# A change to a kernel

A Trainium2 kernel in raw Bass. Each change is traced through the code before it is run; then its result is given, and at the end why.

## The inputs

From the reference program:

~~~python
D_MODEL = 1024
BATCH = 1
SEQ = 1024
DEPTH = 1
N_MEM = 256
D_MIX = D_MODEL
D_RNN = D_MIX // 2
RNN_HEADS = 8
RNN_HEAD_DIM = D_RNN // RNN_HEADS
CONV_WIDTH = 4
LRU_C = 8.0
D_POOL = D_MIX // 4
POOL_WINDOWS = (2, 4, 8, 16)
POOL_GROUPS = len(POOL_WINDOWS)
POOL_GROUP_DIM = D_POOL // POOL_GROUPS
MAX_WINDOW = max(POOL_WINDOWS)
D_XATTN = D_MIX // 4
XATTN_HEADS = 4
XATTN_HEAD_DIM = D_XATTN // XATTN_HEADS
D_IN = 2 * D_RNN + D_POOL + D_XATTN
N_EXPERTS = 32
TOP_K = 4
D_FF = D_MODEL
SWIGLU_ALPHA = 1.702
SWIGLU_LIMIT = 7.0
MOE_BLOCK = 128
RMS_EPS = 1e-6
kernel_name = "hymba_rglru_pool_memxattn_moe"
_drawn_inputs = setup_inputs
def setup_inputs(seed: int = 0) -> dict:
    key = jax.random.key(seed)
    ks = jax.random.split(key, 24)
    f32 = jnp.float32
    L = DEPTH
    def nrm(k, shape, scale):
        return jax.random.normal(k, shape, f32) * scale
    a_c = jax.random.uniform(ks[9], (L, D_RNN), f32, 0.9, 0.999)
    a0 = a_c ** (1.0 / LRU_C)
    lru_lambda = jnp.log(a0) - jnp.log1p(-a0)
    return {
        "x": nrm(ks[0], (BATCH, SEQ, D_MODEL), 1.0),
        "mem": nrm(ks[1], (BATCH, N_MEM, D_MODEL), 1.0),
        "norm_mix_g": 1.0 + nrm(ks[2], (L, D_MODEL), 0.02),
        "w_in": nrm(ks[3], (L, D_MODEL, D_IN), D_MODEL ** -0.5),
        "conv_w": nrm(ks[4], (L, CONV_WIDTH, D_RNN), CONV_WIDTH ** -0.5),
        "conv_b": nrm(ks[5], (L, D_RNN), 0.01),
        "w_rg_a": nrm(ks[6], (L, RNN_HEADS, RNN_HEAD_DIM, RNN_HEAD_DIM), RNN_HEAD_DIM ** -0.5),
        "b_rg_a": nrm(ks[7], (L, D_RNN), 0.01),
        "w_rg_i": nrm(ks[8], (L, RNN_HEADS, RNN_HEAD_DIM, RNN_HEAD_DIM), RNN_HEAD_DIM ** -0.5),
        "b_rg_i": nrm(ks[10], (L, D_RNN), 0.01),
        "lru_lambda": lru_lambda,
        "w_pool": nrm(ks[11], (L, POOL_GROUPS, POOL_GROUP_DIM, POOL_GROUP_DIM), POOL_GROUP_DIM ** -0.5),
        "pool_scale": 1.0 + nrm(ks[12], (L, D_POOL), 0.1),
        "mem_norm_g": 1.0 + nrm(ks[13], (L, D_MODEL), 0.02),
        "w_mem_kv": nrm(ks[14], (L, D_MODEL, 2 * D_XATTN), D_MODEL ** -0.5),
        "w_out": nrm(ks[15], (L, D_MIX, D_MODEL), D_MIX ** -0.5),
        "norm_ffn_g": 1.0 + nrm(ks[16], (L, D_MODEL), 0.02),
        "w_router": nrm(ks[17], (L, D_MODEL, N_EXPERTS), D_MODEL ** -0.5),
        "b_router": nrm(ks[18], (L, N_EXPERTS), 0.01),
        "w_gu": nrm(ks[19], (L, N_EXPERTS, D_MODEL, 2 * D_FF), D_MODEL ** -0.5),
        "b_gu": nrm(ks[20], (L, N_EXPERTS, 2 * D_FF), 0.01),
        "w_down": nrm(ks[21], (L, N_EXPERTS, D_FF, D_MODEL), D_FF ** -0.5),
        "b_down": nrm(ks[22], (L, N_EXPERTS, D_MODEL), 0.01),
        "final_norm_g": 1.0 + nrm(ks[23], (D_MODEL,), 0.02),
    }
def setup_inputs(seed=0):
    import zlib
    import numpy as np
    out = dict(_drawn_inputs(seed))
    spreads = {}
    factors = {'b_rg_a': 52.001,
     'b_rg_i': 31.595,
     'mem_norm_g': 4.605,
     'b_gu': 8.0,
     'b_down': 8.0,
     'final_norm_g': 8.448,
     'b_router': 2.97}
    for name, (base, spread) in spreads.items():
        noise = np.random.default_rng([zlib.crc32(name.encode()), seed]).standard_normal(out[name].shape)
        drawn = base * np.exp(spread * noise) if base else spread * noise
        out[name] = __import__('jax').numpy.asarray(drawn.astype(out[name].dtype))
    for name, factor in factors.items():
        out[name] = (out[name] * factor).astype(out[name].dtype)
    return out
~~~

## The kernel

This version passes the check below. Parts that the changes do not touch are left out, as marked.

~~~python
import concourse.bass as bass
import numpy as np
from concourse import mybir
from contextlib import ExitStack
F32 = mybir.dt.float32
F32R = mybir.dt.float32r
I32 = mybir.dt.int32
U32 = mybir.dt.uint32
ALU = mybir.AluOpType
ACT = mybir.ActivationFunctionType
AX = mybir.AxisListType
P = 128
SEQ, D = 1024, 1024
TT, KT = SEQ // P, D // P
HALF = 512
N_MEM = 256
MT = N_MEM // P
D_RNN, D_POOL, D_XATTN = 512, 256, 256
D_IN = 2 * D_RNN + D_POOL + D_XATTN
RT, PT_ = D_RNN // P, D_POOL // P
CONV = 4
POOL_WINDOWS = (2, 4, 8, 16)
PAD = max(POOL_WINDOWS)
HEADS, HD = 4, 64
E, TOPK = 32, 4
FF = D
EPS = 1e-6
LRU_C = 8.0
SWIGLU_ALPHA, SWIGLU_LIMIT = 1.702, 7.0
UNIT = 256
TAIL = P // 2
CAP = SEQ
UNITS_PER_E = CAP // UNIT
DUMP = P
ROWS = SEQ + DUMP
# ... lines 36 to 43 stand in the diff
    eng.wait_ge(sem, value)
    eng.sem_inc(held, 1)
def ring_value(item, slots):
    return 16 * (item // slots + 1)
def mixer_phase(nc, dram, scratch, shared):
    ctx = ExitStack()
    with ctx:
        start = {"raw": shared["raw_start"]}
        def sb(name, shape, dt=F32):
            tensor = ctx.enter_context(nc.sbuf_tensor(name, shape, dt))
            start[name] = nc.sbuf_base - int(np.prod(shape[1:])) * 4
            return tensor
        def split_in(name, shape, of, byte=0):
            return nc.alloc_sbuf_tensor_at(name, shape, F32R, offset=start[of] + byte)
        def sem(name):
            return ctx.enter_context(nc.semaphore(name))
        raw, utab, ps = shared["raw"], shared["utab"], shared["ps"]
        def bank(i, n=1):
# ... lines 62 to 68 stand in the diff
        w_in_split = [split_in(f"w_in_split{i}", [P, 2, KT, P], "mixedT", (RT + 2 * i) * SEQ * 4) for i in range(2)]
        region_c = sb("region_c", [P, 3 * (PAD + SEQ) + 4 * SEQ])
        def c_tile(i):
            if i < 3:
                return region_c[:, i * (PAD + SEQ):(i + 1) * (PAD + SEQ)]
            o = 3 * (PAD + SEQ) + (i - 3) * SEQ
            return region_c[:, o:o + SEQ]
        u_pad, r_pad, i_pad = c_tile(0), c_tile(1), c_tile(2)
        uc, a_t, m_t, g_t = c_tile(3), c_tile(4), c_tile(5), c_tile(6)
        x2 = [c_tile(0)[:, 0:D], c_tile(1)[:, 0:D]]
        h2 = [c_tile(2)[:, 0:D], c_tile(3)]
        h2T = [c_tile(4).rearrange("p (k t) -> p k t", k=KT), c_tile(5).rearrange("p (k t) -> p k t", k=KT)]
        g2_row = c_tile(6)
        region_d = sb("region_d", [P, KT * 2 * D_XATTN + KT * N_MEM])
        w_kv_sb = region_d[:, 0:KT * 2 * D_XATTN].rearrange("p (k n) -> p k n", k=KT)
        memnT = region_d[:, KT * 2 * D_XATTN:].rearrange("p (k m) -> p k m", k=KT)
        prob = region_d[:, 0:2 * D].rearrange("p (b h m) -> p b h m", b=2, h=HEADS)
        probT = region_d[:, 2 * D:4 * D].rearrange("p (b h c t) -> p b h c t", b=2, h=HEADS, c=MT)
        qT = region_d[:, 4 * D:4 * D + 2 * SEQ].rearrange("p (c t) -> p c t", c=2)
        mixed_hi = [split_in(f"mixed_hi{i}", [P, KT, P], "w_in_sb", i * D * 4) for i in range(2)]
        mixed_lo = [split_in("mixed_lo0", [P, KT, P], "w_in_sb", 2 * D * 4), split_in("mixed_lo1", [P, KT, P], "region_d")]
        kT = sb("kT", [P, 2, N_MEM])
        v_sb = sb("v_sb", [P, MT, D_XATTN])
        ident = sb("ident", [P, P])
        lower = sb("lower", [P, P])
        ones = sb("ones", [P, P])
        blockdiag = sb("blockdiag", [P, 10, P])
        vrows = sb("vrows", [64, P])
        vec = sb("vec", [P, V_N])
        small = sb("small", [P, 64])
        lam = sb("lam", [P, 8, RT])
        inv_w = sb("inv_w", [P, PT_, PAD])
        iota_e = sb("iota_e", [P, E])
        iota_p = sb("iota_p", [P, 1])
        tokid = sb("tokid", [P, TT], I32)
        empty = a_t[:, 0:2 * UNIT].bitcast(I32).rearrange("p (s w) -> p s w", w=2)
        w_r_sb = sb("w_r_sb", [P, KT, E])
        b_r_row = sb("b_r_row", [P, E])
        logits = sb("logits", [P, E])
        top8 = sb("top8", [P, 8])
        idx8 = sb("idx8", [P, 8], U32)
        idxf = sb("idxf", [P, TOPK])
        onehot = sb("onehot", [P, TOPK, E])
        picked = sb("picked", [P, TOPK, E])
        mask = sb("mask", [P, E])
        run = sb("run", [P, E])
        slotm = sb("slotm", [P, E])
        slotf = sb("slotf", [P, TOPK])
        sloti = sb("sloti", [P, TT, TOPK], I32)
        entry = sb("entry", [P, TT, TOPK, 2], I32)
        gexp = sb("gexp", [P, TOPK])
        cnt = sb("cnt", [P, 8, E])
        ucol = sb("ucol", [P, 12])
        mx = sb("mx", [P, 4, HEADS])
        ss, ms, sd, rs = (small[:, i * 10:(i + 1) * 10] for i in range(4))
        ss2, ms2, sd2, rs2 = (small[:, 40 + i * 2:42 + i * 2] for i in range(4))
        rows_in = [sem(f"rows_in{i}") for i in range(7)]
        w_in_in = [sem(f"w_in_in{i}") for i in range(3)]
        vrows_in, bd_in, kv_in, wout_in, router_in = (sem(n) for n in ("vrows_in", "bd_in", "kv_in", "wout_in", "router_in"))
        gain_in = sem("gain_in_ffn")
        consts, bd_zero, zero_set, zero_out, table_set = (sem(n) for n in ("consts", "bd_zero", "zero_set", "zero_out", "table_set"))
        vecT_ready, vec_done, lam_abs, lam_exp, lam_done, inv_done = (sem(n) for n in ("vecT_ready", "vec_done", "lam_abs", "lam_exp", "lam_done", "inv_done"))
        ss_done, ms_done, sd_done, xn_done, xT_ready, xT_done = (sem(n) for n in ("ss_done", "ms_done", "sd_done", "xn_done", "xT_ready", "xT_done"))
        proj_ready, kv_ready, kv_done = (sem(n) for n in ("proj_ready", "kv_ready", "kv_done"))
        u_done, pu_done, conv_done, gates_ready, sig_done, tanh_done, neg_done, mult_done, gelu_done, rnn_done = (
            sem(n) for n in ("u_done", "pu_done", "conv_done", "gates_ready", "sig_done", "tanh_done", "neg_done", "mult_done", "gelu_done", "rnn_done"))
        pads_zero, d_done, pool_ready, pool_done, q_done = (sem(n) for n in ("pads_zero", "d_done", "pool_ready", "pool_done", "q_done"))
        s_ready, nmax_done, exp_done, prob_done, pT_ready, pT_done, o_ready, o_done = (
            sem(n) for n in ("s_ready", "nmax_done", "exp_done", "prob_done", "pT_ready", "pT_done", "o_ready", "o_done"))
        out_ready, x2_done, ss2_done, ms2_done, sd2_done, h2_done, h2T_ready, h2T_done = (
            sem(n) for n in ("out_ready", "x2_done", "ss2_done", "ms2_done", "sd2_done", "h2_done", "h2T_ready", "h2T_done"))
        stored = [sem("stored0"), sem("stored1")]
        logits_ready, logits_done, top_done, gexp_done, mask_done, rank_ready, slot_done, scattered = (
            sem(n) for n in ("logits_ready", "logits_done", "top_done", "gexp_done", "mask_done", "rank_ready", "slot_done", "scattered"))
        ucol_done, utab_ready = sem("ucol_done"), sem("utab_ready")
        x_hi_done, w_in_scaled, w_in_hi_done, w_in_lo_done = (sem(n) for n in ("x_hi_done", "w_in_scaled", "w_in_hi_done", "w_in_lo_done"))
        w_out_hi_done, w_out_lo_done, mixed_hi_done, mixed_lo_done = (
            sem(n) for n in ("w_out_hi_done", "w_out_lo_done", "mixed_hi_done", "mixed_lo_done"))
        dve_step, pool_step = sem("dve_step"), sem("pool_step")
        NORMED = TT + MT
# ... lines 149 to 160 left out
        def _(sp):
# ... lines 162 to 190 left out
            sp.dma_start(landing, dram["w_out"][0].rearrange("(k p) n -> p k n", p=P)).then_inc(wout_in, 16)
# ... lines 192 to 201 left out
            for j in range(RAW):
# ... lines 203 to 208 left out
        def _(pool):
# ... lines 210 to 249 left out
            pool.iota(empty[:, :, 0].rearrange("p (b s) -> p b s", b=2), [[0, 2], [1, P]], base=SEQ,
# ... lines 251 to 253 left out
            pool.dma_start(scratch["acc"][SEQ:ROWS, :], r_pad[:, 0:D]).then_inc(zero_out, 16)
            pool.dma_start(scratch["h2"][SEQ:ROWS, :], r_pad[:, 0:D]).then_inc(zero_out, 16)
# ... lines 256 to 272 left out
        def _(act):
# ... lines 274 to 311 left out
            def u_evac(c):
                if c:
                    act.wait_ge(conv_done, c)
                for h in range(2):
                    act.wait_ge(proj_ready, 4 * c + h + 1)
                    nc.scalar.activation(u_pad[:, PAD + h * HALF:PAD + (h + 1) * HALF], bank(2 * ((2 * c) % 2) + h)[:, 0, :],
# ... lines 318 to 320 left out
            for c in range(RT):
# ... lines 322 to 324 left out
                for h in range(2):
                    act.wait_ge(proj_ready, 4 * c + 2 + h + 1)
                    nc.scalar.activation(g_t[:, h * HALF:(h + 1) * HALF], bank(2 + h)[:, 0, :],
# ... lines 328 to 336 left out
                r_f, i_f = r_pad[:, 0:SEQ], i_pad[:, 0:SEQ]
# ... lines 338 to 347 left out
            for j in range(PT_):
# ... lines 349 to 354 left out
                for h in range(2):
                    act.wait_ge(proj_ready, 2 * n + h + 1)
                    nc.scalar.activation(u_pad[:, PAD + h * HALF:PAD + (h + 1) * HALF], bank(2 * (n % 2) + h)[:, 0, :],
                                         ACT.Copy).then_inc(pu_done, 1)
            for j in range(2):
                n = 2 * RT + PT_ + j
                for h in range(2):
                    act.wait_ge(proj_ready, 2 * n + h + 1)
                    nc.scalar.activation(qT[:, j, h * HALF:(h + 1) * HALF], bank(2 * (n % 2) + h)[:, 0, :],
# ... lines 364 to 385 left out
            def w_out_hi(k):
                act.wait_ge(wout_in, 16)
                nc.scalar.activation(hi_part[:, k, :], landing[:, k, :], ACT.Copy).then_inc(w_out_hi_done, 1)
# ... lines 389 to 434 left out
        def _(dve):
# ... lines 436 to 467 left out
            def w_out_lo(k):
                dve.wait_ge(w_out_hi_done, k + 1)
                V.tensor_tensor(lo_part[:, k, :], landing[:, k, :], hi_part[:, k, :].bitcast(F32), ALU.subtract)\
# ... lines 471 to 513 left out
            r_f, i_f = r_pad[:, 0:SEQ], i_pad[:, 0:SEQ]
            def conv(c):
                dve.wait_ge(u_done, 2 * c + 2)
                tap = [vec[:, V_CONVW + w * RT + c:V_CONVW + w * RT + c + 1] for w in range(CONV)]
                link(V.tensor_scalar(uc, u_pad[:, PAD:PAD + SEQ], tap[CONV - 1], vec[:, V_CONVB + c:V_CONVB + c + 1],
                                     ALU.mult, ALU.add))
                for w in range(CONV - 1):
                    ins = V.scalar_tensor_tensor(uc, u_pad[:, U0 + w:U0 + w + SEQ], tap[w], uc, ALU.mult, ALU.add)
# ... lines 522 to 551 left out
            for j in range(PT_):
                w_in_lo(2 * RT + 2 + j)
                dve.wait_ge(pu_done, 2 * j + 2)
                W = PAD + SEQ
# ... lines 556 to 680 left out
        def _(pe):
# ... lines 682 to 694 left out
            def project(n):
                pe.wait_ge(w_in_lo_done, n + 1)
                w_hi, w_lo = (w_in_split[n % 2][:, i, :, :] for i in range(2))
                for h in range(2):
# ... lines 699 to 708 left out
                    acc, cols = bank(2 * (n % 2) + h)[:, 0, :], slice(h * HALF, (h + 1) * HALF)
# ... lines 710 to 726 left out
            def gates(c):
# ... lines 728 to 733 left out
                for g in range(2):
                    for h in range(2):
                        last = T.matmul(bank(4 + 2 * g + h)[:, 0, :], blockdiag[:, g * RT + c, :],
                                        uc[:, h * HALF:(h + 1) * HALF], start=True, stop=True)
# ... lines 738 to 744 left out
            def pool_map(j):
# ... lines 746 to 748 left out
                for h in range(2):
                    last = T.matmul(bank(4 + 2 * j + h)[:, 0, :], blockdiag[:, 2 * RT + j, :],
                                    m_t[:, h * HALF:(h + 1) * HALF], start=True, stop=True)
# ... lines 752 to 805 left out
            def out_project(t):
# ... lines 807 to 811 left out
                for k in range(KT):
# ... lines 813 to 815 left out
                    for h in range(2):
                        acc, cols = bank(2 * (t % 2) + h)[:, 0, :], slice(h * HALF, (h + 1) * HALF)
# ... lines 818 to 852 left out
def load_half(sp, dram, shared, expert, j):
    at = bass.ds(expert, 1) if not isinstance(expert, int) else slice(expert, expert + 1)
    c, h = j // 2, j % 2
    ks = slice(h * HALFK, (h + 1) * HALFK)
    slot, signal = shared["raw"][:, j % RAW, :, :], shared["raw_in"][j % RAW]
# ... lines 858 to 863 left out
    else:
        w = dram["w_down"][0, at].rearrange("a (k p) n -> p (a k) n", p=P)
        lo = (c - GU_CH) * HALF
        for g in range(2):
            part = slice(h * HALFK + g * HALFK // 2, h * HALFK + (g + 1) * HALFK // 2)
            sp.dma_start(slot[:, g * HALFK // 2:(g + 1) * HALFK // 2, :], w[:, part, lo:lo + HALF]).then_inc(signal, 16)
def expert_phase(nc, dram, scratch, shared):
    ctx = ExitStack()
    with ctx:
        def sb(name, shape, dt=F32):
            return ctx.enter_context(nc.sbuf_tensor(name, shape, dt))
        def sem(name):
            return ctx.enter_context(nc.semaphore(name))
        raw, utab, ps, raw_in = shared["raw"], shared["utab"], shared["ps"], shared["raw_in"]
        w_hi = sb("w_hi", [P, SPLIT, HALFK, HALF], F32R)
        w_lo = sb("w_lo", [P, SPLIT, HALFK, HALF], F32R)
# ... lines 880 to 885 left out
        gu = sb("gu", [P, 2, 2, HALF])
        sg = sb("sg", [P, 2, 2, HALF // 2])
# ... lines 888 to 908 left out
        def unit_value(eng, row, u, top):
            return eng.value_load(utab[0:1, bass.ds(u + row * P, 1)], min_val=0, max_val=top)
        def n_units(eng):
            return eng.value_load(utab[0:1, 3 * P:3 * P + 1], min_val=1, max_val=E + TOPK * SEQ // UNIT)
        @block.sync
        def _(sp):
            n = n_units(sp)
            with sp.Fori(0, n) as u:
                expert = unit_value(sp, 0, u, E - 1)
                after = unit_value(sp, 0, u + 1, E - 1)
                for j in range(RAW, RAW + 2 * CH):
                    hold(sp, lo_done, 2 * CH * u + j - RAW + 1, held["sp"])
# ... lines 921 to 926 left out
        def _(pool):
# ... lines 928 to 958 left out
            load_list(next_list, unit_value(pool, 1, 0, E * CAP - UNIT), next_in)
# ... lines 960 to 965 left out
            gather(unit_value(pool, 2, 0, 2))
            pool.dma_start(y[0:1, :, :].rearrange("p b n -> p (b n)"), dram["b_gu"][0, bass.ds(unit_value(pool, 0, 0, E - 1), 1)])\
                .then_inc(b_gu_in, 16)
            pool.wait_ge(x_in, 32)
            for i in range(2):
                pool.dma_start(stand_in[:, :], scratch["table"][0:1, :]).then_inc(added, 16)
                pool.wait_ge(added, 16 * (i + 1))
            pool.wait_ge(b_gu_in, 16)
            gate_up_bias_spread(y)
            with pool.Fori(0, n) as u:
                expert = unit_value(pool, 0, u, E - 1)
                expert_next = unit_value(pool, 0, u + 1, E - 1)
                row0 = unit_value(pool, 1, u, E * CAP - UNIT)
                row0_next = unit_value(pool, 1, u + 1, E * CAP - UNIT)
                two = unit_value(pool, 2, u, 2)
                two_next = unit_value(pool, 2, u + 1, 2)
                for c in range(GU_CH):
                    par = c % 2
                    hold(pool, sig_done, 2 * (GU_CH * u + c + 1), held["pool"])
                    def swiglu(nb, c=c, par=par):
                        gate, up = gu[:, par, 0:nb, 0:Q], gu[:, par, 0:nb, Q:2 * Q]
                        G.tensor_tensor(gate, gate, sg[:, par, 0:nb, :], ALU.mult).then_inc(pool_step, 1)
                        pool.wait_ge(pool_step, GU_CH * u + c + 2)
                        G.tensor_tensor(up, up, gate, ALU.mult).then_inc(h_done, 1)
                    with pool.If(two > 0):
                        swiglu(2)
                    with pool.Else():
                        swiglu(1)
                    if c == 0:
                        hold(pool, x_in, 32 * (u + 1), held["pool"])
                        load_list(next_list, row0_next, next_in)
                        hold(pool, added, 32 * u + 32, held["pool"])
                        load_list(this_list, row0, this_in)
                        pool.dma_start(y[0:1, 0, :], dram["b_down"][0, bass.ds(expert, 1)]).then_inc(b_dn_in, 16)
                    if c == 1:
                        hold(pool, next_in, 16 * (u + 2), held["pool"])
                        hold(pool, xT_ready, KT // 2 * (u + 1), held["pool"])
                        gather(two_next)
                        hold(pool, b_dn_in, 16 * (u + 1), held["pool"])
                        G.partition_broadcast(b_dn_row[:, :], y[0:1, 0, :]).then_inc(b_dn_done, 1)
                hold(pool, xT_ready, KT // 2 * (u + 2), held["pool"])
                gate_up_bias(expert_next)
                hold(pool, b_gu_in, 16 * (u + 2), held["pool"])
                gate_up_bias_spread(x_rows)
                hold(pool, y_gated, DN_CH * (u + 1), held["pool"])
                def add_second(rows):
                    pool.indirect_dma_start(
                        out=scratch["acc"], out_offset=bass.IndirectOffsetOnAxis(ap=this_list[0:rows, 1, 0:1], axis=0),
                        in_=y[0:rows, 1, :], in_offset=None, compute_op=ALU.add).then_inc(added, 16)
                with pool.If(two > 0):
                    with pool.If(two > 1):
                        add_second(P)
                    with pool.Else():
                        add_second(TAIL)
                with pool.Else():
                    pool.dma_start(stand_in[:, :], scratch["table"][0:1, :]).then_inc(added, 16)
                pool.indirect_dma_start(
                    out=scratch["acc"], out_offset=bass.IndirectOffsetOnAxis(ap=this_list[:, 0, 0:1], axis=0),
                    in_=y[:, 0, :], in_offset=None, compute_op=ALU.add).then_inc(added, 16)
            hold(pool, added, 32 * n + 32, held["pool"])
            hold(pool, x_in, 32 * (n + 1), held["pool"])
            hold(pool, next_in, 16 * (n + 1), held["pool"])
        @block.scalar
        def _(act):
            n = n_units(act)
            def split_hi(j):
                nc.scalar.activation(w_hi[:, j % SPLIT, :, :], raw[:, j % RAW, :, :], ACT.Copy).then_inc(hi_done, 1)
            def x_hi(nb):
                def emit(g):
                    nc.scalar.activation(rounded(xT, g, nb),
                                         transposed(6 + g % 2, nb),
                                         ACT.Copy).then_inc(xT_hi_done, 1)
                return emit
            def next_x(base, two, groups):
                with act.If(two > 0):
                    for g in groups:
                        act.wait_ge(xT_ready, base + g + 1)
                        x_hi(2)(g)
                with act.Else():
                    for g in groups:
                        act.wait_ge(xT_ready, base + g + 1)
# ... lines 1047 to 1056 stand in the diff
                def sigmoid(c):
                    hold(act, gmin_done, 2 * (GU_CH * u + c) + 1, held["act"])
                    def for_nb(nb):
                        up = gu[:, c % 2, 0:nb, Q:2 * Q]
                        nc.scalar.activation(sg[:, c % 2, 0:nb, :], gu[:, c % 2, 0:nb, 0:Q], ACT.Sigmoid,
                                             scale=SWIGLU_ALPHA).then_inc(sig_done, 1)
                        act.wait_ge(gmin_done, 2 * (GU_CH * u + c) + 2)
                        nc.scalar.activation(up, up, ACT.Copy, bias=1.0).then_inc(sig_done, 1)
                    with act.If(two > 0):
                        for_nb(2)
                    with act.Else():
                        for_nb(1)
                def h_hi(c):
                    hold(act, hT_ready, GU_CH * u + c + 1, held["act"])
                    for_nb = lambda nb: nc.scalar.activation(
                        rounded(hT, c, nb),
                        transposed(4 + c % 2, nb),
                        ACT.Copy).then_inc(hT_hi_done, 1)
                    with act.If(two > 0):
                        for_nb(2)
                    with act.Else():
                        for_nb(1)
                def gate_y(c):
                    i = c - GU_CH
                    hold(act, y_biased, DN_CH * u + i + 1, held["act"])
                    cols = slice(i * HALF, (i + 1) * HALF)
                    gates = this_list[:, :, 1].bitcast(F32)
                    hold(act, this_in, 16 * (u + 1), held["act"])
                    with act.If(two > 0):
                        nc.scalar.activation(y[:, 1, cols], y[:, 1, cols], ACT.Copy, scale=gates[:, 1:2])
                        nc.scalar.activation(y[:, 0, cols], y[:, 0, cols], ACT.Copy, scale=gates[:, 0:1]).then_inc(y_gated, 1)
                    with act.Else():
                        nc.scalar.activation(y[:, 0, cols], y[:, 0, cols], ACT.Copy, scale=gates[:, 0:1]).then_inc(y_gated, 1)
                def refill(c, h):
                    j = 2 * (c + AHEAD) + h
                    def emit():
                        act.wait_ge(mm_done, 2 * (CH * u + c) + h + 1)
                        act.wait_ge(raw_in[j % RAW], 32 * 2 * CH // RAW * u + 32 * (j // RAW + 1))
                        split_hi(j)
                    if j < 2 * CH:
                        emit()
                    else:
                        with act.If(u + 1 < n):
                            emit()
                for c in range(CH):
                    if c == GU_CH:
                        h_hi(c - 1)
                        next_x(KT // 2 * (u + 1), two_next, (0, 1))
                    if c == CH - 1:
                        next_x(KT // 2 * (u + 1), two_next, (2, 3))
                    refill(c, 0)
                    if c == CH - 1:
                        gate_y(c - 1)
                    if 0 < c < GU_CH:
                        h_hi(c - 1)
                    if c == GU_CH - 1:
                        sigmoid(c)
                    refill(c, 1)
                    if c < GU_CH - 1:
                        sigmoid(c)
                gate_y(CH - 1)
        @block.vector
        def _(dve):
            V = nc.vector
            n = n_units(dve)
            dve.sem_inc(acc_free, 2)
            dve.sem_inc(hT_lo_done, 1)
            def split_lo(j, before):
                dve.wait_ge(hi_done, before + j + 1)
                V.tensor_tensor(w_lo[:, j % SPLIT, :, :], raw[:, j % RAW, :, :], w_hi[:, j % SPLIT, :, :].bitcast(F32),
                                ALU.subtract).then_inc(lo_done, 1)
            def remainders(buf, pair, bank, two, signal, wait):
                def sub(rows, b0, nb, at):
                    cols = buf[:, 2 * pair:2 * pair + 2, :]
                    hi = cols.rearrange("p k (b s t) -> p k b s t", b=2, s=2)[:, :, b0:b0 + nb, 0, 0:rows]
                    out = cols[:, :, at:at + rows].unsqueeze(2) if nb == 1 else \
                        cols.rearrange("p k (b s t) -> p k b s t", b=2, s=2)[:, :, :, 1, :]
                    return V.tensor_tensor(out, transposed(bank, 2)[:, :, b0:b0 + nb, 0:rows], hi.bitcast(F32), ALU.subtract)
                wait()
                if two == 2:
                    sub(P, 0, 2, P).then_inc(signal, 1)
                else:
                    if two == 1:
                        sub(TAIL, 1, 1, 2 * P + TAIL)
                    sub(P, 0, 1, P).then_inc(signal, 1)
            def per_blocks(two, emit):
                with dve.If(two > 0):
                    with dve.If(two > 1):
                        emit(2)
                    with dve.Else():
                        emit(1)
                with dve.Else():
                    emit(0)
            def next_x(base, two, groups):
                def emit(case):
                    for g in groups:
# ... lines 1153 to 1161 stand in the diff
                def evacuate(c):
                    hold(dve, mm_done, 2 * (CH * u + c) + 2, held["dve"])
                    if c < GU_CH:
                        if c == 0:
                            hold(dve, b_gu_done, u + 1, held["dve"])
                        if c >= 2:
                            hold(dve, hT_ready, GU_CH * u + c - 1, held["dve"])
                        bias = b_gu_row[:, :, c * Q:(c + 1) * Q]
                        dst = lambda nb: gu[:, c % 2, 0:nb, :]
                    else:
                        if c == GU_CH:
                            hold(dve, b_dn_done, u + 1, held["dve"])
                            hold(dve, added, 32 * u + 32, held["dve"])
                        i = c - GU_CH
                        bias = b_dn_row[:, i * HALF:(i + 1) * HALF].rearrange("p (g q) -> p g q", g=2)
                        dst = lambda nb: y[:, 0:nb, i * HALF:(i + 1) * HALF]
                    def biased(out, acc, bias, nb):
                        return V.tensor_tensor(out.rearrange("p b (g q) -> p b g q", g=2),
                                               acc.rearrange("p b (g q) -> p b g q", g=2),
                                               bias.unsqueeze(1).broadcast_to([bias.shape[0], nb, 2, HALF // 2]), ALU.add)
                    acc = ps[:, 2 * (c % 2):2 * (c % 2) + 2, :]
                    def clip(nb):
                        gate, up = gu[:, c % 2, 0:nb, 0:Q], gu[:, c % 2, 0:nb, Q:2 * Q]
                        V.tensor_scalar(gate, gate, SWIGLU_LIMIT, None, ALU.min).then_inc(gmin_done, 1)
                        V.tensor_scalar(up, up, -SWIGLU_LIMIT, SWIGLU_LIMIT, ALU.max, ALU.min).then_inc(gmin_done, 1)
                    def finish(nb):
                        if c >= GU_CH:
                            V.engine_nop().then_inc(y_biased, 1)
                        if c < GU_CH:
                            dve.wait_ge(acc_free, CH * u + c + 3)
                            clip(nb)
                    with dve.If(two > 0):
                        with dve.If(two > 1):
                            biased(dst(2), acc, bias, 2).then_inc(acc_free, 1)
                            dve.sem_inc(tail_step, 1)
                        with dve.Else():
                            tail = dst(2)[0:TAIL, 1:2, :]
                            biased(tail, acc[TAIL:P, 1:2, :], bias[TAIL:P], 1).then_inc(tail_step, 1)
                            biased(dst(1), acc[:, 0:1, :], bias, 1)
                            dve.wait_ge(tail_step, CH * u + c + 1)
                            V.tensor_tensor(tail, acc[0:TAIL, 1:2, :], tail, ALU.add).then_inc(acc_free, 1)
                        finish(2)
                    with dve.Else():
                        biased(dst(1), acc[:, 0:1, :], bias, 1).then_inc(acc_free, 1)
                        dve.sem_inc(tail_step, 1)
                        finish(1)
                def h_lo(c):
                    hold(dve, hT_hi_done, GU_CH * u + c + 1, held["dve"])
                    per_blocks(two, lambda case: remainders(hT, c, 4 + c % 2, case, hT_lo_done, lambda: None))
                def refill(c, h):
                    j = 2 * (c + AHEAD) + h
                    if j < 2 * CH:
                        split_lo(j, 2 * CH * u)
                    else:
                        with dve.If(u + 1 < n):
                            split_lo(j, 2 * CH * u)
                for c in range(CH):
                    if c == GU_CH:
                        h_lo(c - 1)
                        next_x(KT // 2 * (u + 1), two_next, (0, 1))
                    if c == CH - 1:
                        next_x(KT // 2 * (u + 1), two_next, (2, 3))
                    refill(c, 0)
                    evacuate(c)
                    if 0 < c < GU_CH:
                        h_lo(c - 1)
                    refill(c, 1)
        @block.tensor
        def _(pe):
            T = nc.tensor
            n = n_units(pe)
            def transpose_x(base, two, after_unit, groups=range(KT // 2)):
                for g in groups:
                    if g >= 2 or after_unit:
                        pe.wait_ge(xT_lo_done, base + g - 1)
                    def block_of(b, g=g):
                        for j in range(2):
                            last = T.transpose(ps[:, 6 + g % 2, (2 * j + b) * P:(2 * j + b + 1) * P],
                                               x_rows[:, b, (2 * g + j) * P:(2 * g + j + 1) * P], ident[:, :])
                        return last
# ... lines 1242 to 1246 left out
            transpose_x(0, unit_value(pe, 2, 0, 2), False)
            with pe.Fori(0, n) as u:
                two = unit_value(pe, 2, u, 2)
                two_next = unit_value(pe, 2, u + 1, 2)
                def part(c, b, ks):
                    xs = xT if c < GU_CH else hT
                    out = ps[:, 2 * (c % 2) + b, :]
                    for k in ks:
                        slot, kk = (2 * c + k // HALFK) % SPLIT, k % HALFK
# ... lines 1256 to 1260 left out
                def tail_part(c, ks):
                    xs = xT if c < GU_CH else hT
                    out = ps[:, 2 * (c % 2) + 1, :]
                    for k in ks:
                        slot, kk = (2 * c + k // HALFK) % SPLIT, k % HALFK
# ... lines 1266 to 1268 left out
                def steps(c, ks):
                    pe.wait_ge(lo_done, 2 * CH * u + 2 * c + ks[0] // HALFK + 1)
# ... lines 1271 to 1290 left out
                first_half, second_half = range(HALFK), range(HALFK, KT)
# ... lines 1292 to 1302 left out
                steps(GU_CH, range(HALFK, KT - 2))
# ... lines 1304 to 1312 left out
def final_phase(nc, dram, scratch, out):
    ctx = ExitStack()
    with ctx:
        def sb(name, shape, dt=F32):
            return ctx.enter_context(nc.sbuf_tensor(name, shape, dt))
        def sem(name):
            return ctx.enter_context(nc.semaphore(name))
# ... lines 1320 to 1358 left out
def hymba_moe_kernel(nc, dram, out):
# ... lines 1360 to 1364 left out
    with ExitStack() as ctx:
        shared = {
            "raw": ctx.enter_context(nc.sbuf_tensor("raw_weights", [P, RAW, HALFK, HALF], F32)),
            "raw_start": nc.sbuf_base - RAW * HALFK * HALF * 4,
            "utab": ctx.enter_context(nc.sbuf_tensor("unit_table", [1, 4 * P], I32)),
            "ps": ctx.enter_context(nc.psum_tensor("ps", [P, 8, HALF], F32)),
            "raw_in": [ctx.enter_context(nc.semaphore(f"raw_in{i}")) for i in range(RAW)],
# ... lines 1372 to 1378 left out
def kernel(**inputs):
# ... lines 1380 to 1389 left out
    out = nc.dram_tensor("out_rows", (1, SEQ, D), _mybir.dt.float32, kind="ExternalOutput").ap()
# ... lines 1391 to 1393 left out
~~~

## The check

Each version is built for the chip and then run in the instruction-level simulator with its race detector on. The run must end, and the outputs must be finite and agree with the reference within bounds. A version can fail by a data race, a semaphore race, a deadlock, NaN or inf, wrong values, a read of memory that it has not written, or a refusal by the build. The simulator fills memory that was never written with NaN and refuses most reads of bytes that still belong to an earlier tile.

## Change 1, to the kernel above

~~~diff
--- before.py
+++ after.py
@@ -36,8 +36,8 @@
 GU_CH, DN_CH = 4, 2
 CH = GU_CH + DN_CH
 HALFK = KT // 2
-RAW = 4
-SPLIT = 6
+RAW = 6
+SPLIT = 4
 AHEAD = SPLIT // 2
 V_CONVW, V_CONVB, V_BA, V_BI, V_LAM, V_PS, V_GMIX, V_GMEM, V_N = 0, 16, 20, 24, 28, 32, 34, 42, 50
 def hold(eng, sem, value, held):
@@ -62,7 +62,7 @@
             return ps[:, i:i + n, :]
         rows = sb("rows", [P, 3, D])
         hi_part = sb("hi_part", [P, KT, SEQ], F32R)
-        landing = raw[:, :, :, :].rearrange("p r k n -> p (r k n)").rearrange("p (k t) -> p k t", k=KT)
+        landing = raw[:, 0:KT * SEQ // (HALFK * HALF), :, :].rearrange("p r k n -> p (r k n)").rearrange("p (k t) -> p k t", k=KT)
         lo_part = split_in("lo_part", [P, KT, SEQ], "raw")
         mixedT = sb("mixedT", [P, KT, SEQ])
         w_in_sb = sb("w_in_sb", [P, 3, KT, P])
@@ -1047,10 +1047,9 @@
                         x_hi(1)(g)
             act.preload_act_table(ACT.Sigmoid)
             for j in range(SPLIT):
-                if j == RAW:
-                    next_x(0, unit_value(act, 2, 0, 2), range(KT // 2))
                 act.wait_ge(raw_in[j % RAW], 32 * (j // RAW + 1))
                 split_hi(j)
+            next_x(0, unit_value(act, 2, 0, 2), range(KT // 2))
             with act.Fori(0, n) as u:
                 two = unit_value(act, 2, u, 2)
                 two_next = unit_value(act, 2, u + 1, 2)
@@ -1153,9 +1152,8 @@
                         remainders(xT, g, 6 + g % 2, case, xT_lo_done, lambda g=g: dve.wait_ge(xT_hi_done, base + g + 1))
                 per_blocks(two, emit)
             for j in range(SPLIT):
-                if j == RAW:
-                    next_x(0, unit_value(dve, 2, 0, 2), range(KT // 2))
                 split_lo(j, 0)
+            next_x(0, unit_value(dve, 2, 0, 2), range(KT // 2))
             with dve.Fori(0, n) as u:
                 two = unit_value(dve, 2, u, 2)
                 two_next = unit_value(dve, 2, u + 1, 2)
~~~

### Trace

1. Hunks in order.
   - Constants: `RAW` 4→6 and `SPLIT` 6→4, so `AHEAD` 3→2. This touches `raw`, `raw_in`, `w_hi`, `w_lo` and every `% RAW` or `% SPLIT`.
   - `landing` becomes a view of the first `KT * SEQ // (HALFK * HALF)` slots of `raw`.
   - ACT prologue: `next_x` moves behind the split loop.
   - DVE prologue: the same move.

2. Does `landing` keep its shape? 8192 // 2048 = 4 slots, each 4*512*4 = 8192 bytes, so 32768 bytes, rearranged to k=8, t=1024. `lo_part` at `start["raw"]` covers the same 32768 bytes. `raw_start` subtracts `RAW * HALFK * HALF * 4` = 49152, the new size, so the alias starts at slot 0. Slots 4 and 5 lie past both views. The waits before the mixer prefetch are left out; the new slots overlap neither view.

3. Does the mixer phase fit? Bytes per partition:
   - raw 49152, utab 2048, rows 12288, hi_part 32768, mixedT 32768, w_in_sb 12288: 141312.
   - region_c 7216*4 = 28864 and region_d 24576: 194752.
   - kT and v_sb 4096, ident/lower/ones 1536, blockdiag 5120, vrows 512: 206016.
   - vec 200, small 256, lam 128, inv_w 128, iota_e 128, iota_p 4, tokid 32: 206892.
   - w_r_sb 1024, b_r_row 128, logits 128, top8/idx8/idxf 80: 208252.
   - onehot and picked 1024, mask/run/slotm 384, slotf 16, sloti 128, entry 256, gexp 16, cnt 1024, ucol 48, mx 64: 211212.

   The Trainium skill's SBUF page leaves about 208 KiB. The margin is about 1,600, and rounding the small tensors to 32 bytes costs about 116. It fits, narrowly. The expert phase gains 16384 in `raw` and loses 32768 in `w_hi` and `w_lo`.

4. Do the ring indices close over a unit? 2*CH = 12 is divisible by both 6 and 4. Half 12 lands in raw slot 0 and split slot 0, the positions of half 0 in the next unit. The wait `32 * 2 * CH // RAW * u + 32 * (j // RAW + 1)` is 64u + 32*(j//6+1). At u=0, j=5 waits for 32, j=6 for 64, j=12 for 96; at u=1, j=4 waits for 96 on slot 4, its third fill. Two 16-increments per half supply these.

5. Can SP overwrite a slot still being read? `range(RAW, RAW + 2 * CH)` is 6..17, and the wait is `2 * CH * u + j - RAW + 1`. Load 6 waits for lo_done 12u+1, load 12 for 12u+7, load 17 for 12u+12. Each value is the remainder of half j-6, and that subtraction follows the ACT copy through `hi_done`. Each `raw_in` therefore has one fill in flight. The last unit's guard is in lines left out.

6. Can ACT overwrite split weights under the PE? `refill(c, h)` makes j = 2c+4+h, split slot (2c+h)%4, the slot of half 2c+h. `mm_done` must reach 12u+2c+h+1 first. For c=0, half 4 replaces half 0; for c=3,h=1, half 11 replaces half 7; for c=5,h=1, half 15 replaces half 11. `split_lo(j)` waits for hi_done 12u+j+1: four prologue splits plus 12 per unit give that count. The slots are safe.

7. Does the shorter lookahead form a cycle? The PE needs half 2c+h by `lo_done`, now supplied in refill(c-2,h).
   - Half 8 comes from refill(2,0), before ACT's h_hi(1) and DVE's evacuate(2).
   - Half 9 follows h_hi(1)/h_lo(1), which need the transposed h of chunk 1; chunk 4's k=2,3 already need it.
   - Half 10 comes before h_hi(2). Half 11 follows sigmoid(3) and h_lo(2), which need chunk 3 finished and h of chunk 2; chunk 4's k=4,5 need the latter before chunk 5.
   - Halves 12 and 13 follow h_hi(3) and next_x groups 0 and 1. Halves 14 and 15 follow groups 2 and 3, and evacuate(5) before 15. These serve unit u+1.

   The PE's full order is partly left out; the printed `steps(GU_CH, range(HALFK, KT - 2))` is consistent with this. No printed wait closes a cycle.

8. Does the prologue move alter the order? Formerly `next_x` stood at j==4, after halves 0..3; now it follows a loop of exactly 0..3. All four are prefetched, and DVE needs only hi_done 1..4 before xT. The PE's transposes of groups 2 and 3 wait on xT_lo_done, which DVE reaches.

9. `raw_in` grows by two semaphores; the printed mixer names total about 89, with the shared ones under the 256 on the core, of which some are reserved. SP's 12 holds per unit are unchanged.

10. The riskiest new access is half j=2c+4+h over a four-slot ring, closed by `act.wait_ge(mm_done, 2 * (CH * u + c) + h + 1)`. The space margin of about 1,600 bytes and the omitted PE order are the remaining doubts. A pass is the forecast.

Verdict before the run: it passes the check (chance of passing: 82 in 100).

### Result

The version passed the check.

## Why change 1 passed

A near version deadlocked:

~~~text
DeadlockException: Deadlock detected!
simulate(): machine quiescent with 6 timeline(s) still parked — deadlock:
  Core 0: PE waits for DVE, DVE waits for ACT, ACT waits for PE.
  The program has branches, so an instruction said to be still to come may never run.
  Core 0: PE is stuck at I-4718 (CompareAndBranch, just before kernel.py:1239): xT_lo_done (Sem208) is 0 and must be >= 1. DVE I-4509 (TensorTensor, kernel.py:1134) would add 1, but comes 154 instructions after I-4253, where DVE is stuck; 11 more instructions would add to it.
[cut]
~~~

From that version to this one:

~~~diff
--- before.py
+++ after.py
@@ -1048,8 +1048,7 @@
             act.preload_act_table(ACT.Sigmoid)
             for j in range(SPLIT):
-                if j == RAW:
-                    next_x(0, unit_value(act, 2, 0, 2), range(KT // 2))
                 act.wait_ge(raw_in[j % RAW], 32 * (j // RAW + 1))
                 split_hi(j)
+            next_x(0, unit_value(act, 2, 0, 2), range(KT // 2))
             with act.Fori(0, n) as u:
                 two = unit_value(act, 2, u, 2)
@@ -1154,7 +1153,6 @@
                 per_blocks(two, emit)
             for j in range(SPLIT):
-                if j == RAW:
-                    next_x(0, unit_value(dve, 2, 0, 2), range(KT // 2))
                 split_lo(j, 0)
+            next_x(0, unit_value(dve, 2, 0, 2), range(KT // 2))
             with dve.Fori(0, n) as u:
                 two = unit_value(dve, 2, u, 2)
~~~

The change could most easily have broken in the ACT and DVE prologues. Both ran `for j in range(SPLIT):` with `if j == RAW:` guarding the first `next_x`. With `RAW = 6` and `SPLIT = 4`, j takes 0 to 3, so that test is never true and the first unit's x is never rounded or split. This version moves `next_x(0, unit_value(..., 2, 0, 2), range(KT // 2))` behind the loop on both engines, so it is emitted whatever the two constants are.

The near version's run shows what the moved line prevents. PE is stuck with `xT_lo_done` at 0 and needing 1: that is `pe.wait_ge(xT_lo_done, base + g - 1)` at base 0, g = 2, in the prologue `transpose_x`. The only prologue increments of that semaphore come from DVE's `next_x`, which was not emitted. DVE's remaining increments stand inside its `Fori`, where DVE waits for ACT. ACT waits for PE, likely at `act.wait_ge(mm_done, ...)` in the first refill, since PE never reaches a matmul.

The rule comes from the code: a prologue step guarded by equality with a constant disappears when the loop bound no longer exceeds that constant. The message confirms the resulting cycle.

On a chip. No chip run of this version is shown, and a pass in the simulator leaves that open.

The trace in hindsight. Step 8 decided it, but only in part: it asked whether the move alters order and noted that the transposes of groups 2 and 3 wait on `xT_lo_done`. It did not say that `if j == RAW` would never fire with the new constants, so the move reads as harmless rather than required. The recount agrees: 211212 bytes in the mixer phase before rounding, about 1,600 under the limit of about 208 KiB, and 12 halves per unit divisible by 6 and 4. The pass settles the space doubt of step 3 and, for the simulator, the PE order that step 7 left open on omitted lines. Step 5's last-unit guard also rested on left-out lines.

To carry over. When two ring constants change so that one no longer exceeds the other, look for equality tests against a constant inside loops bounded by the other, and confirm that the guarded step is still emitted once on every engine that owes it.
